# A change to a kernel

A Trainium2 kernel in raw Bass for eight cores. Each change is traced through the code before it is run; then its result is given, and at the end why.

## The inputs

From the reference program:

~~~python
D_MODEL = 1024
BATCH = 4
SEQ = 4096
DEPTH = 1
CTX_LEN = 256
GRID_W = 64
HG_HEADS = 8
HG_HEAD_DIM = 128
HG_WIDTH = HG_HEADS * HG_HEAD_DIM
CONV_WIDTH = 1024
CONV_K = 3
MIX_WIDTH = HG_WIDTH + CONV_WIDTH
HG_COLS = 5 * HG_WIDTH
CONV_COLS = 4 * CONV_WIDTH
IN_COLS = HG_COLS + CONV_COLS
CHUNK = 64
EPS = 1e-6
def setup_inputs(seed: int = 0) -> dict:
    key = jax.random.key(seed)
    ks = jax.random.split(key, 13)
    f32 = jnp.float32
    x = jax.random.normal(ks[0], (BATCH, SEQ, D_MODEL), f32)
    c = jax.random.normal(ks[1], (BATCH, D_MODEL), f32)
    ctx = jax.random.normal(ks[2], (BATCH, CTX_LEN, D_MODEL), f32)
    c_ctx = jax.random.normal(ks[3], (D_MODEL,), f32)
    norm_w = 1.0 + 0.02 * jax.random.normal(ks[4], (DEPTH, D_MODEL), f32)
    w_ada = 0.5 * D_MODEL ** -0.5 * jax.random.normal(ks[5], (DEPTH, D_MODEL, 3 * D_MODEL), f32)
    b_ada = 0.02 * jax.random.normal(ks[6], (DEPTH, 3 * D_MODEL), f32)
    w_in = D_MODEL ** -0.5 * jax.random.normal(ks[7], (DEPTH, D_MODEL, IN_COLS), f32)
    hg_lb_logits = 0.1 * jax.random.normal(ks[8], (2, DEPTH + 1, HG_WIDTH), f32)
    hg_onorm_w = 1.0 + 0.02 * jax.random.normal(ks[9], (DEPTH, HG_HEAD_DIM), f32)
    conv_w = CONV_K ** -0.5 * jax.random.normal(ks[10], (DEPTH, CONV_K, CONV_WIDTH), f32)
    w_out = MIX_WIDTH ** -0.5 * jax.random.normal(ks[11], (DEPTH, MIX_WIDTH, D_MODEL), f32)
    final_norm_w = 1.0 + 0.02 * jax.random.normal(ks[12], (D_MODEL,), f32)
    return {'x': x, 'c': c, 'ctx': ctx, 'c_ctx': c_ctx, 'norm_w': norm_w, 'w_ada': w_ada,
            'b_ada': b_ada, 'w_in': w_in, 'hg_lb_logits': hg_lb_logits, 'hg_onorm_w': hg_onorm_w,
            'conv_w': conv_w, 'w_out': w_out, 'final_norm_w': final_norm_w}
~~~

## The kernel

This version passes the check below. Parts that the changes do not touch are left out, as marked.

~~~python
import numpy as np
from contextlib import ExitStack
import concourse.bass as bass
import concourse.mybir as mybir
from concourse.bass_utils import run_bass_kernel_spmd
F32 = mybir.dt.float32
BF16 = mybir.dt.bfloat16
AF = mybir.ActivationFunctionType
ALU = mybir.AluOpType
EPS = 1e-6
class Cfg:
    def __init__(self, D=1024, NH=8, NCC=8, T_OWN=2048, T_PRE=2048, T_CTX=256, GRID_W=64):
        self.D, self.NH, self.NCC = D, NH, NCC
        self.T_OWN, self.T_PRE, self.T_CTX, self.GRID_W = T_OWN, T_PRE, T_CTX, GRID_W
        self.KD = D // 128
        self.NM = NH + NCC
        self.HALF = min(512, D)
        self.NHALF = D // self.HALF
FULL = Cfg()
def build(cfg):
    D, NH, NCC, KD, NM = cfg.D, cfg.NH, cfg.NCC, cfg.KD, cfg.NM
    T_OWN, T_PRE, T_CTX = cfg.T_OWN, cfg.T_PRE, cfg.T_CTX
    HALF, NHALF = cfg.HALF, cfg.NHALF
    NBO, NBP = T_OWN // 512, T_PRE // 512
    NCO, NCX = T_OWN // 128, T_CTX // 128
    GW = cfg.GRID_W
    nc = bass.Bass("TRN2", target_bir_lowering=False)
    dt = lambda n, s, k="ExternalInput": nc.dram_tensor(n, s, F32, kind=k).ap()
    x_pre, x_own, x_ctx = dt("x_pre", [T_PRE, D]), dt("x_own", [T_OWN, D]), dt("x_ctx", [T_CTX, D])
    cvec_d = dt("cvec", [128, KD * 2])
    wss_d = dt("w_ss", [KD, 128, 2 * D])
# ... lines 32 to 44 left out
    out_d = dt("out", [T_OWN, D], "ExternalOutput")
    pe, act, dve, pool, sp = nc.tensor, nc.scalar, nc.vector, nc.gpsimd, nc.sync
    with ExitStack() as es:
        names = """d_lbl d_misc d_fw d_c d_ss0 d_ss1 d_ss2 d_ss3 d_ga d_gb d_x0 d_x1 d_x2 d_x3 d_x4 d_x5 d_x6 d_x7
            d_pa0 d_pa1 d_pa2 d_pa3 d_pa4 d_pa5 d_pa6 d_pa7 d_zb
            d_wh0 d_wh1 d_wc0 d_wc1 d_wo0 d_wo1 d_wo2 d_wo3 d_xr0 d_xr1 d_xr2 d_out0 d_out1 d_out2
            g_const g_ones v_lb a_lb a_c v_c p_ada a_row v_row p_mT v_mod a_sqx a_ln a_rstd g_xs p_xT a_ev v_ev
            p_z a_sg p_v v_v a_f v_E g_cy v_kh p_kT v_kt p_P v_S v_rep p_ga v_gate
            p_gt p_g p_z0 p_z1 p_q p_h p_v2 p_cg p_one p_bg p_kT2 p_PF p_PG p_AT p_o p_out
            a_sgt a_sgg a_kt a_s0 a_s1 a_ln2 a_q a_hs a_sq a_v a_rF a_rG a_ep a_en a_rl a_rs a_fsq a_fln a_frs
            v_k v_c1 v_c2 v_t2 v_t3 v_sil v_fin v_UF v_UG v_m v_sc2 v_mr v_sF v_sG v_u v_yt v_ot
            g_bb g_q g_yc g_SF g_SG g_y g_acc g_yx""".split()
        S = {n: es.enter_context(nc.semaphore(n)) for n in names}
        sb = lambda st, n, s, d=F32: st.enter_context(nc.sbuf_tensor("s_" + n, s, d))
# ... lines 59 to 74 left out
        pb = [es.enter_context(nc.psum_tensor(f"pb{i}", [128, 512], F32)) for i in range(8)]
        stP = ExitStack()
        NXT = 8
        xt = [sb(stP, f"xt{i}", [128, D]) for i in range(NXT)]
# ... lines 79 to 81 left out
        W = sb(stP, "W", [128, 4 * 2 * D])
        junk = sb(stP, "junk", [128, D], BF16)
# ... lines 84 to 87 left out
        wss = [W[:, i * 2 * D:(i + 1) * 2 * D] for i in range(4)]
# ... lines 89 to 94 left out
        preps = [("pre", 3), ("pre", 2), ("own", 3), ("pre", 1), ("own", 2), ("pre", 0), ("own", 1), ("ctx", 0), ("own", 0)]
        NPREP = len(preps)
        prep_tiles = [NCX if k == "ctx" else 4 for k, b in preps]
        tile0 = [sum(prep_tiles[:p]) for p in range(NPREP)]
        NT = sum(prep_tiles)
        prep_of = [p for p in range(NPREP) for i in range(prep_tiles[p])]
        ssq = sb(stP, "ssq", [128, NT]); rstd = sb(stP, "rstd", [128, NT])
        prep_of_pre = {b: p for p, (k, b) in enumerate(preps) if k == "pre"}
        P_CTX = [p for p, (k, b) in enumerate(preps) if k == "ctx"][0]
        def hT_dest(p, j):
            kind, b = preps[p]
            if kind == "own":
                return hT_own[:, b, j, :]
            return hTc[:, j, :] if kind == "ctx" else hTp[(NBP - 1 - b) % 2][:, j, :]
# ... lines 109 to 111 left out
        NJ = len(jobs)
        NJP = NBP * NH
        def vidx(n):
            return n if n < NJP else NJP + (n - NJP) // 2
        def last_job(i):
            return i if i < NJP else NJP + 2 * (i - NJP) + 1
        def xT_groups(n):
            if n >= NJP:
                return []
            g, i = n // 4, n % 4
            return [(g + 1, 2 * i), (g + 1, 2 * i + 1)]
        def consts_pool(e):
            def step(inst):
                return inst.then_inc(S["g_const"], 1)
            step(e.memset(ident_f[:], 0.0))
            e.wait_ge(S["g_const"], 1)
            step(e.affine_select(out=ident_f[:], in_=ident_f[:], pattern=[[-1, 128]], compare_op=ALU.not_equal,
                                 fill=1.0, base=0, channel_multiplier=1))
            e.wait_ge(S["g_const"], 2)
            step(e.tensor_copy(out=ident_b[:], in_=ident_f[:]))
            step(e.memset(maskA, 1.0))
            step(e.memset(maskB, 1.0))
            step(e.memset(scanmask[:], 1.0))
            step(e.memset(ones_b[:], 1.0))
            e.wait_ge(S["g_const"], 7)
            step(e.affine_select(out=maskA, in_=maskA, pattern=[[1, 128]], compare_op=ALU.is_ge,
                                 fill=0.0, base=0, channel_multiplier=-1))
            step(e.affine_select(out=maskB, in_=maskB, pattern=[[-1, 128]], compare_op=ALU.is_ge,
                                 fill=0.0, base=0, channel_multiplier=1))
            step(e.memset(scanmask[:].rearrange("p (c t) -> p c t", t=65)[:, :, 0:1], 0.0))
        first = [pb[6], pb[7], pb[0], pb[1], pb[3], pb[4], pb[5], pb[6]]
        mrow = W[0:2, 0:2 * D]
        def stageP_sp(e):
            e.dma_start(out=cv[:].rearrange("p a b -> p (a b)"), in_=cvec_d[:, :]).then_inc(S["d_c"], 16)
            def load_ss(c):
                if c >= 4:
                    e.wait_ge(S["p_ada"], c - 3)
                e.dma_start(out=wss[c % 4], in_=wss_d[c, :, :]).then_inc(S[f"d_ss{c % 4}"], 16)
            def load_xt(xi):
                p = prep_of[xi]
                kind, b = preps[p]
                xd = {"pre": x_pre, "own": x_own, "ctx": x_ctx}[kind]
                row = (4 * b + xi - tile0[p]) * 128
                if xi >= NXT:
                    e.wait_ge(S["p_xT"], KD * (prep_of[xi - NXT] + 1))
                e.dma_start(out=xt[xi % NXT][:], in_=xd[row:row + 128, :]).then_inc(S[f"d_x{xi % NXT}"], 16)
            load_ss(0)
            load_ss(1)
            load_ss(2)
            load_ss(3)
            e.dma_start(out=lbl[:].rearrange("p a b c -> p (a b c)"), in_=lbl_d[:, :]).then_inc(S["d_lbl"], 16)
            e.dma_start(out=onw[:], in_=onw_d[:, :]).then_inc(S["d_misc"], 16)
            e.dma_start(out=convw[:].rearrange("p a b -> p (a b)"), in_=convw_d[:, :]).then_inc(S["d_misc"], 16)
            e.dma_start(out=normw[:], in_=normw_d[:, :]).then_inc(S["d_misc"], 16)
            e.dma_start(out=badafm[:], in_=badafm_d[:, :]).then_inc(S["d_misc"], 16)
            for xi in range(4):
                load_xt(xi)
            for c in range(4, KD):
                load_ss(c)
            e.dma_start(out=gate_bc[:], in_=badag_d[:, :]).then_inc(S["d_gb"], 16)
            for xi in range(4, NT):
                load_xt(xi)
        def job_keysT(e, n):
            h, d, hT, N, k, own = jobs[n]
            tb = pb[3][:, :].bitcast(BF16)
            e.wait_ge(S["v_kh"], n + 1)
            if n > 0:
                e.wait_ge(S["v_kt"], n)
            for i in range(N // 128):
                tr = e.transpose(out=tb[:, i * 128:(i + 1) * 128], in_=khat[n % 3][:, i * 128:(i + 1) * 128], identity=ident_b[:])
            tr.then_inc(S["p_kT"], 1)
        def job_outer(e, n):
            h, d, hT, N, k, own = jobs[n]
            e.wait_ge(S["v_kt"], n + 1)
            e.wait_ge(S["v_v"], vidx(n) + 1)
            bank = pb[(4 if d == 0 else 6) + h // 4]
            for i in range(N // 128):
                opens = i == 0 and h % 4 == 0 and (d == 1 or k == 0)
                closes = i == N // 128 - 1 and k == NBP and h % 4 == 3
                mm = e.matmul(bank[:, (h % 4) * 128:(h % 4 + 1) * 128], lhsT=kts[n % 2][:, i, :], rhs=vt[vidx(n) % 3][:, i, :],
                              start=opens, stop=closes)
            mm.then_inc(S["p_P"], 1)
        def stageP_pe(e):
            def xT(p, j, bank):
                G = prep_tiles[p]
                for i in range(G):
                    tr = e.transpose(out=bank[:, i * 128:(i + 1) * 128], in_=xt[(tile0[p] + i) % NXT][:, j * 128:(j + 1) * 128],
                                     identity=ident_f[:])
                tr.then_inc(S["p_xT"], 1)
            def ada(c):
                e.wait_ge(S[f"d_ss{c % 4}"], 16 * (c // 4 + 1))
                for g in range(4):
                    mm = e.matmul(pb[2 + g][0:2, :], lhsT=sc2[:, c, :], rhs=wss[c % 4][:, g * 512:(g + 1) * 512],
                                  start=(c == 0), stop=(c == KD - 1))
                mm.then_inc(S["p_ada"], 1)
            def rows_to_columns():
                for col in range(2 * KD):
                    g = col // 4
                    e.wait_ge(S["a_row" if g % 2 == 0 else "v_row"], g // 2 + 1)
                    tr = e.transpose(out=pb[2][:, 2 * col:2 * col + 2], in_=mrow[:, col * 128:(col + 1) * 128], identity=ident_f[0:2, 0:2])
                tr.then_inc(S["p_mT"], 1)
            e.wait_ge(S["v_c"], 1)
            for c in range(KD - 2):
                ada(c)
            e.wait_ge(S["g_xs"], 4)
            e.wait_ge(S["g_const"], 3)
            for j in range(4):
                xT(0, j, first[j])
            ada(KD - 2)
            ada(KD - 1)
            rows_to_columns()
            for j in range(4, 7):
                xT(0, j, first[j])
            e.wait_ge(S["a_ev"], 1)
            xT(0, 7, first[7])
            for n in range(NJ):
                h, d, hT, N, k, own = jobs[n]
                if k == 0:
                    e.wait_ge(S[f"d_pa{h}"], 16)
                if k < NBP and h == 0:
                    e.wait_ge(S["a_ev"], 4 * (prep_of_pre[NBP - 1 - k] + 1))
                    e.wait_ge(S["v_ev"], 4 * (prep_of_pre[NBP - 1 - k] + 1))
                if n == NJP:
                    e.wait_ge(S["a_ev"], 4 * NPREP)
                    e.wait_ge(S["v_ev"], 4 * NPREP)
                    e.wait_ge(S["d_zb"], 16)
                if n >= 2:
                    e.wait_ge(S["a_sg"], n - 1)
                for j in range(KD):
                    mm = e.matmul(pb[n % 2][:, 0:N], lhsT=wpa[:, h, 0, j, :] if d == 0 else wzb[:, h, j, :], rhs=hT[:, j, 0:N],
                                  start=(j == 0), stop=(j == KD - 1))
                mm.then_inc(S["p_z"], 1)
                if n >= 3:
                    job_outer(e, n - 3)
                for p, j in xT_groups(n):
                    if j == 0:
                        e.wait_ge(S["g_xs"], tile0[p] + prep_tiles[p])
                    if j % 2 == 0:
                        e.wait_ge(S["a_ev"], 4 * p + j // 2)
                    else:
                        e.wait_ge(S["v_ev"], 4 * p + j // 2)
                    xT(p, j, pb[6 + j % 2])
                if own:
# ... lines 255 to 263 left out
        def evict_args(p, j):
            which = 1 if preps[p][0] == "ctx" else 0
            return which, prep_tiles[p] * 128
        def stageP_act(e):
            def squares(p, i):
                xi = tile0[p] + i
                e.wait_ge(S[f"d_x{xi % NXT}"], 16 * (xi // NXT + 1))
                if xi > 0:
                    e.wait_ge(S["a_sqx"], xi)
                e.activation(out=junk[:], in_=xt[xi % NXT][:], func=AF.Square, accum_out=ssq[:, xi:xi + 1]).then_inc(S["a_sqx"], 1)
            def rstds(p):
                c0, c1 = tile0[p], tile0[p] + prep_tiles[p]
                e.wait_ge(S["a_sqx"], c1)
                e.activation(out=rstd[:, c0:c1], in_=ssq[:, c0:c1], func=AF.Ln, scale=1.0 / D, bias=EPS).then_inc(S["a_ln"], 1)
                e.wait_ge(S["a_ln"], p + 1)
                e.activation(out=rstd[:, c0:c1], in_=rstd[:, c0:c1], func=AF.Exp, scale=-0.5).then_inc(S["a_rstd"], 1)
            def evict(p, j, bank):
                which, N = evict_args(p, j)
                e.wait_ge(S["p_xT"], KD * p + j + 1)
                e.activation(out=hT_dest(p, j), in_=bank[:, 0:N], func=AF.Identity,
                             scale=gvec[:, j, which:which + 1], bias=modsb[:, j, which:which + 1]).then_inc(S["a_ev"], 1)
            e.wait_ge(S["d_c"], 16)
            e.activation(out=csg[:], in_=cv[:], func=AF.Sigmoid).then_inc(S["a_c"], 1)
            e.wait_ge(S["v_lb"], 1)
            e.activation(out=oml[:], in_=lbd[:], func=AF.Sigmoid, scale=-1.0).then_inc(S["a_lb"], 1)
            for i in range(4):
                squares(0, i)
            rstds(0)
            for i in range(4):
                squares(1, i)
            rstds(1)
            e.wait_ge(S["p_ada"], KD)
            for g in (0, 2):
                e.activation(out=mrow[:, g * 512:(g + 1) * 512], in_=pb[2 + g][0:2, :], func=AF.Copy).then_inc(S["a_row"], 1)
            e.wait_ge(S["v_mod"], 2)
            for j in range(0, KD, 2):
                evict(0, j, first[j])
            e.wait_ge(S["v_lb"], 2)
            e.wait_ge(S["g_ones"], 5)
            for n in range(NJ):
                h, d, hT, N, k, own = jobs[n]
                e.wait_ge(S["p_z"], n + 1)
                if n >= 2:
                    e.wait_ge(S["v_kh"], n - 1)
                    e.wait_ge(S["v_E"], n - 1)
                    if n - 2 < NJP:
                        e.wait_ge(S["g_cy"], n - 1)
                e.activation(out=sgp[n % 2][:, 0:N], in_=pb[n % 2][:, 0:N], func=AF.Sigmoid, scale=-1.0).then_inc(S["a_sg"], 1)
                e.wait_ge(S["a_sg"], n + 1)
                f0 = 1 if d == 1 else 513 - N
                e.activation(out=fp[n % 2][:, f0:f0 + N], in_=sgp[n % 2][:, 0:N], func=AF.Identity,
                             scale=noml[:, d, h:h + 1], bias=1.0).then_inc(S["a_f"], 1)
                for p, j in xT_groups(n):
                    if j % 2 == 0:
                        evict(p, j, pb[6])
                g, i = n // 4, n % 4
                if g + 2 < NPREP:
                    if i in (1, 2):
                        for x in range(2 * i - 2, min(2 * i, prep_tiles[g + 2])):
                            squares(g + 2, x)
                    if i == 2:
                        rstds(g + 2)
        def stageP_dve(e):
            def evict(p, j, bank):
                which, N = evict_args(p, j)
                e.wait_ge(S["p_xT"], KD * p + j + 1)
                e.tensor_scalar(out=hT_dest(p, j), in0=bank[:, 0:N], scalar1=gvec[:, j, which:which + 1],
                                scalar2=modsb[:, j, which:which + 1], op0=ALU.mult, op1=ALU.add).then_inc(S["v_ev"], 1)
            def keys_copy(n):
                N = jobs[n][3]
                e.wait_ge(S["p_kT"], n + 1)
                if n >= 2:
                    e.wait_ge(S["p_P"], n - 1)
                e.tensor_copy(out=kts[n % 2][:, 0:N // 128, :],
                              in_=pb[3][:, :].bitcast(BF16)[:, 0:N].rearrange("p (a b) -> p a b", b=128)).then_inc(S["v_kt"], 1)
            def keys(n):
                h, d, hT, N, k, own = jobs[n]
                e.wait_ge(S["v_E"], n + 1)
                if n >= 3:
                    e.wait_ge(S["p_kT"], n - 2)
                e.scalar_tensor_tensor(out=khat[n % 3][:, 0:N], in0=sgp[n % 2][:, 0:N], scalar=oml[:, d, h:h + 1],
                                       in1=Ep[n % 2][:, 0:N], op0=ALU.mult, op1=ALU.mult).then_inc(S["v_kh"], 1)
            def scan(n):
                h, d, hT, N, k, own = jobs[n]
                e.wait_ge(S["a_f"], n + 1)
                if d == 0:
                    if 0 < k:
                        e.wait_ge(S["g_cy"], NH * (k - 1) + h + 1)
                    e.tensor_tensor_scan(out=Ep[n % 2][:, 0:N][:, ::-1], data0=fp[n % 2][:, 514 - N:514][:, ::-1], data1=ones512[:, 0:N],
                                         initial=carry[:, h:h + 1] if k > 0 else 1.0, op0=ALU.mult, op1=ALU.mult).then_inc(S["v_E"], 1)
                else:
                    e.tensor_tensor_scan(out=Ep[n % 2][:, 0:N], data0=fp[n % 2][:, 0:N], data1=ones512[:, 0:N], initial=1.0,
                                         op0=ALU.mult, op1=ALU.mult).then_inc(S["v_E"], 1)
            e.wait_ge(S["a_c"], 1)
            e.tensor_tensor(out=sc2[:], in0=cv[:], in1=csg[:], op=ALU.mult).then_inc(S["v_c"], 1)
            e.wait_ge(S["d_lbl"], 16)
            e.tensor_tensor(out=lbd[:], in0=lbl[:, :, 0, :], in1=lbl[:, :, 1, :], op=ALU.subtract).then_inc(S["v_lb"], 1)
            e.wait_ge(S["a_lb"], 1)
            e.tensor_scalar(out=noml[:], in0=oml[:], scalar1=-1.0, scalar2=None, op0=ALU.mult).then_inc(S["v_lb"], 1)
            e.wait_ge(S["p_ada"], KD)
            for g in (1, 3):
                e.tensor_copy(out=mrow[:, g * 512:(g + 1) * 512], in_=pb[2 + g][0:2, :]).then_inc(S["v_row"], 1)
            e.wait_ge(S["d_misc"], 64)
            e.wait_ge(S["p_mT"], 1)
            e.tensor_tensor(out=modsb[:], in0=pb[2][:, 0:4 * KD].rearrange("p (a b) -> p a b", b=2),
                            in1=badafm[:].rearrange("p (a o) -> p a o", o=1).to_broadcast([128, 2 * KD, 2]),
                            op=ALU.add).then_inc(S["v_mod"], 1)
            e.wait_ge(S["v_mod"], 1)
            e.scalar_tensor_tensor(out=gvec[:], in0=modsb[:, KD:2 * KD, :], scalar=1.0,
                                   in1=normw[:].rearrange("p (a o) -> p a o", o=1).to_broadcast([128, KD, 2]),
                                   op0=ALU.add, op1=ALU.mult).then_inc(S["v_mod"], 1)
            e.wait_ge(S["v_mod"], 2)
            for j in range(1, KD, 2):
                evict(0, j, first[j])
            e.wait_ge(S["g_ones"], 5)
            for n in range(NJ):
                h, d, hT, N, k, own = jobs[n]
# ... lines 381 to 389 left out
                if own:
                    i = vidx(n)
                    e.wait_ge(S["p_v"], i + 1)
                    if i >= 3:
                        e.wait_ge(S["p_P"], last_job(i - 3) + 1)
                    e.tensor_copy(out=vt[i % 3][:, 0:N // 128, :], in_=pb[2][:, 0:N].rearrange("p (a b) -> p a b", b=128)).then_inc(S["v_v"], 1)
            keys_copy(NJ - 3)
            scan(NJ - 1)
# ... lines 398 to 401 left out
            for d in range(2):
                for g in range(2):
                    e.tensor_copy(out=Sst[:, 8 * g:8 * g + 8, :].rearrange("p (h d) c -> p d h c", d=2)[:, d],
                                  in_=pb[4 + 2 * d + g][:, :].rearrange("p (h c) -> p h c", c=128)).then_inc(S["v_S"], 1)
        def stageP_pool(e):
            def load_pa(h):
                e.dma_start(out=wpa[:, h].rearrange("p a b c -> p (a b c)"), in_=wpa_d[h, :, :], max_dma_last_dim=4096).then_inc(S[f"d_pa{h}"], 16)
            def scale(p):
                e.wait_ge(S["a_rstd"], p + 1)
                for i in range(prep_tiles[p]):
                    xi = tile0[p] + i
                    e.tensor_scalar(out=xt[xi % NXT][:], in0=xt[xi % NXT][:], scalar1=rstd[:, xi:xi + 1], scalar2=0.0,
                                    op0=ALU.mult, op1=ALU.add).then_inc(S["g_xs"], 1)
            e.wait_ge(S["p_ada"], KD - 3)
            load_pa(0)
            scale(0)
            e.wait_ge(S["p_ada"], KD - 1)
            load_pa(1)
            scale(1)
            e.wait_ge(S["p_ada"], KD)
            load_pa(2)
            load_pa(3)
            e.memset(ones512, 1.0).then_inc(S["g_ones"], 1)
            for i in range(2):
                e.memset(fp[i][:, 0:1], 1.0).then_inc(S["g_ones"], 1)
                e.memset(fp[i][:, 513:514], 1.0).then_inc(S["g_ones"], 1)
            for n in range(NJP):
                h, d, hT, N, k, own = jobs[n]
                e.wait_ge(S["v_E"], n + 1)
                e.tensor_tensor(out=carry[:, h:h + 1], in0=Ep[n % 2][:, 0:1], in1=fp[n % 2][:, 1:2], op=ALU.mult).then_inc(S["g_cy"], 1)
                g, i = n // 4, n % 4
                if n + 4 < NH:
                    load_pa(n + 4)
                if n == 8:
                    e.dma_start(out=W[:, 4 * D:8 * D].bitcast(BF16), in_=wzb_d[:, :], max_dma_last_dim=4096).then_inc(S["d_zb"], 16)
                if i == 2 and g + 2 < NPREP:
                    scale(g + 2)
                if n == 12:
                    e.dma_start(out=wh[0][:], in_=whd_d[0, :, :], max_dma_last_dim=4096).then_inc(S["d_wh0"], 16)
                if n == 16:
# ... lines 442 to 446 left out
        def after_stageP(e):
            e.wait_ge(S["p_P"], NJ)
            e.wait_ge(S["a_ev"], 4 * NPREP)
            e.wait_ge(S["v_ev"], 4 * NPREP)
        stP.close()
        U1 = NH * NBO
# ... lines 453 to 456 left out
        BB = sb(es, "BB", [128, 2, 524])
        EP = sb(es, "EP", [128, 2, 512])
        EN = sb(es, "EN", [128, 2, 512])
# ... lines 460 to 470 left out
        UF = sb(es, "UF", [128, 2, 128]); UG = sb(es, "UG", [128, 3, 128])
# ... lines 472 to 474 left out
        PRJ = pb[0:4]
        KT = pb[4][:, :].bitcast(BF16)
        PP, AT, OO = pb[5], pb[6], pb[7]
        NS = U1 + 5
        NE = U1 + 1
        HB = 261
        def lf_view(k):
            return BB[:, k, 0:2 * HB + 2].rearrange("p (h s) -> p h s", s=HB + 1)[:, :, 0:260].rearrange("p h (c t) -> p h c t", t=65)[:, :, :, 0:64]
        def b_view(k, d):
            return BB[:, k, 1 - d:1 - d + 2 * HB].rearrange("p (h s) -> p h s", s=HB)[:, :, 0:260].rearrange("p h (c t) -> p h c t", t=65)[:, :, :, 0:64]
        def b_col(k, base):
            return BB[:, k, base:base + 260].rearrange("p (c t) -> p c t", t=65)[:, :, 0] if base + 260 <= 524 else \
                BB[:, k, base - 64:base + 196].rearrange("p (c t) -> p c t", t=65)[:, :, 64]
        def by_half(ap):
            return ap.rearrange("p (c h t) -> p h c t", h=2, t=64)
        def blk1(n):
            return n % 4 if (n // 4) % 2 else 3 - n % 4
        def blk2(t):
            return 3 - t % 4 if (t // 4) % 2 else t % 4
        def dF(hd):
            return 0 if hd % 2 else 1
        def unit_of(t):
            return 4 * (t // 4) + 3 - t % 4
        def order(d, b):
            return [4 * b + k for k in (range(4) if d == 0 else range(3, -1, -1))]
        ring, ring_at = [], {}
        for s in range(NS):
            n, m, t = s, s - 1, s - 4
            kinds = []
            if s < NE:
                P1, CV = n < U1, 0 <= m < U1
                kinds = [("gt", m)] * CV + [("g", n)] * P1 + [("z0", n)] * P1 + [("z1", n)] * P1 + [("q", n)] * P1 + \
                    [("h", m)] * CV + [("v", n)] * P1 + [("cg", m)] * CV + [("one", t)] * (t >= 0) + [("bg", m)] * CV
            else:
                for x in range(8):
                    kinds.append(("out", 8 * (s - NE) + x))
# ... lines 511 to 517 left out
        def bank_of(kind, i):
            return PRJ[ring_at[(kind, i)] % 4]
        def take_bank(e, kind, i):
            r = ring_at[(kind, i)]
            if r >= 4:
                was, idx = ring[r - 4]
                e.wait_ge(S[freed_by[was]], idx + 1)
            return PRJ[r % 4]
# ... lines 526 to 536 left out
        MORD = list(range(NH - 1)) + list(range(NH, NM)) + [NH - 1]
        wga = [ymixT[:, (4 + j) if j < 4 else (8 + j), :].bitcast(F32) for j in range(KD)]
        screp = ymixT[:, 11, :].bitcast(F32).rearrange("p (j c) -> p j c", j=KD)
        def stageC_pe(e):
            def gate_ada(j):
                for hf in range(NHALF):
                    mm = e.matmul((AT if hf == 0 else OO)[:, :], lhsT=screp[:, j, :], rhs=wga[j][:, hf * HALF:(hf + 1) * HALF],
                                  start=(j == 0), stop=(j == KD - 1))
                mm.then_inc(S["p_ga"], 1)
            def proj(kind, i, w, b):
                bank = take_bank(e, kind, i)
                for j in range(KD):
                    mm = e.matmul(bank[:, :], lhsT=w[:, j, :], rhs=hT_own[:, b, j, :], start=(j == 0), stop=(j == KD - 1))
                mm.then_inc(S["p_" + kind], 1)
# ... lines 551 to 564 left out
            def outer_G(n, t):
                e.wait_ge(S["a_kt"], t + 4)
                e.wait_ge(S["v_UF"], min(4 * n, 4 * U1))
                for x in range(4):
                    mm = e.matmul(PP[:, x * 128:(x + 1) * 128], lhsT=kt[:, x, :], rhs=vh[:, 4 * blk2(t) + x, :], start=True, stop=True)
                mm.then_inc(S["p_PG"], 1)
            def outer_F(n, t):
                e.wait_ge(S["a_kt"], n + 1)
                e.wait_ge(S["a_v"], n + 1)
                if t >= 0:
                    e.wait_ge(S["v_UG"], 4 * t + 4)
                if n > 0:
                    e.wait_ge(S["v_UF"], 4 * n)
                for x in range(4):
                    mm = e.matmul(PP[:, x * 128:(x + 1) * 128], lhsT=kt[:, 4 + x, :], rhs=vh[:, 4 * blk1(n) + x, :], start=True, stop=True)
                mm.then_inc(S["p_PF"], 1)
            def scores(t, p):
                e.wait_ge(S["v_k"], 2 * unit_of(t) + 2)
                e.wait_ge(S["g_q"], 2 * unit_of(t) + 2)
                if 2 * t + p > 0:
                    e.wait_ge(S["v_m"], 2 * t + p)
                for x in range(2):
                    c = 4 * blk2(t) + 2 * p + x
                    for d in range(2):
                        mm = e.matmul(AT[:, (2 * x + d) * 128:(2 * x + d + 1) * 128], lhsT=kh[:, d, c * 128:(c + 1) * 128],
                                      rhs=qh[:, d, c * 128:(c + 1) * 128], start=True, stop=True)
                mm.then_inc(S["p_AT"], 1)
            def heads_out(t):
                hd, dG = t // 4, 1 - dF(t // 4)
                e.wait_ge(S["v_m"], 2 * t + 2)
                e.wait_ge(S["g_SF"], 4 * (unit_of(t) + 1))
                if t > 0:
                    e.wait_ge(S["v_fin"], t)
                for k, c in enumerate(order(dG, blk2(t))):
                    x = c % 4
                    o = OO[:, x * 128:(x + 1) * 128]
                    cs = slice(c * 128, (c + 1) * 128)
                    e.matmul(o, lhsT=vh[:, c, :], rhs=am[:, x // 2, x % 2, 0, :], start=True, stop=False)
                    e.matmul(o, lhsT=vh[:, c, :], rhs=am[:, x // 2, x % 2, 1, :], start=False, stop=False)
                    e.matmul(o, lhsT=SpF[:, c, :], rhs=qh[:, 1 - dG, cs], start=False, stop=False)
                    e.wait_ge(S["g_SG"], 4 * t + k + 1)
                    mm = e.matmul(o, lhsT=SpG[:, k, :], rhs=qh[:, dG, cs], start=False, stop=True)
                mm.then_inc(S["p_o"], 1)
            def sumsq(t):
                bank = take_bank(e, "one", t)
                e.wait_ge(S["a_sq"], t + 1)
                e.matmul(bank[:, :], lhsT=ones_b[:], rhs=sq, start=True, stop=True).then_inc(S["p_one"], 1)
# ... lines 612 to 624 left out
            for s in range(NE):
# ... lines 626 to 670 left out
                    heads_out(t)
                if CV:
                    proj("cg", m, wv[:, 2], bm)
                if t >= 0:
                    sumsq(t)
                if CV:
                    proj("bg", m, wv[:, 1], bm)
                if 1 <= s <= 3:
                    if s == 1:
                        e.wait_ge(S["d_ga"], 16 * KD)
                        e.wait_ge(S["v_rep"], 1)
                        e.wait_ge(S["v_S"], 4)
# ... lines 683 to 712 left out
        def stageC_act(e):
            after_stageP(e)
            def keys_copy(s, n, t):
                e.wait_ge(S["p_kT2"], s)
                if n > 0 and s > 1:
                    e.wait_ge(S["p_PF"], min(n, U1))
                if t > 0:
                    e.wait_ge(S["p_PG"], t)
                lo, hi = (0 if t >= 0 else 4), (8 if n < U1 else 4)
                e.activation(out=kt[:, lo:hi, :], in_=KT[:, lo * 128:hi * 128].rearrange("p (a b) -> p a b", b=128), func=AF.Copy).then_inc(S["a_kt"], 1)
            def squares(t):
                e.wait_ge(S["p_o"], t + 1)
                if t > 0:
                    e.wait_ge(S["p_one"], t)
                e.wait_ge(S["g_yc"], min(t + 3, U1))
                e.activation(out=sq, in_=OO[:, :], func=AF.Square).then_inc(S["a_sq"], 1)
            def rstd_heads(t):
                e.wait_ge(S["p_one"], t + 1)
                if t > 0:
                    e.wait_ge(S["g_y"], t)
                e.activation(out=rs[:], in_=bank_of("one", t)[:, :], func=AF.Ln, scale=1.0 / 128, bias=EPS).then_inc(S["a_rl"], 1)
                e.wait_ge(S["a_rl"], t + 1)
                e.activation(out=rs[:], in_=rs[:], func=AF.Exp, scale=-0.5).then_inc(S["a_rs"], 1)
# ... lines 736 to 807 left out
            def rstd_rows(p):
                i, k = tiles[p], p % 3
                e.wait_ge(S["g_yx"], p + 1)
                if p == 0:
                    e.wait_ge(S["p_bg"], U1)
                e.activation(out=junk3, in_=yt[k], func=AF.Square, accum_out=fs[:, 0, p:p + 1]).then_inc(S["a_fsq"], 1)
                e.wait_ge(S["a_fsq"], p + 1)
                e.activation(out=fs[:, 1, p:p + 1], in_=fs[:, 0, p:p + 1], func=AF.Ln, scale=1.0 / D, bias=EPS).then_inc(S["a_fln"], 1)
                e.wait_ge(S["a_fln"], p + 1)
                e.activation(out=fs[:, 2, p:p + 1], in_=fs[:, 1, p:p + 1], func=AF.Exp, scale=-0.5).then_inc(S["a_frs"], 1)
# ... lines 818 to 865 left out
            def mask_scores(t, p):
                e.wait_ge(S["p_AT"], 2 * t + p + 1)
                if t > 0:
                    e.wait_ge(S["p_o"], t)
                e.tensor_tensor(out=am[:, p].rearrange("p x d c -> p x (d c)"), in0=AT[:, :].rearrange("p (x y) -> p x y", x=2),
                                in1=mask2[:].rearrange("p (o a) b -> p o (a b)", o=1).to_broadcast([128, 2, 256]),
                                op=ALU.mult).then_inc(S["v_m"], 1)
            def finish(t):
                e.wait_ge(S["a_rs"], t + 1)
                e.scalar_tensor_tensor(out=rs[:], in0=OO[:, :], scalar=onw[:, 0:1], in1=rs[:], op0=ALU.mult, op1=ALU.mult).then_inc(S["v_fin"], 1)
            def keys(n):
                hd = n // 4
                if n >= 4:
                    e.wait_ge(S["p_AT"], 2 * (n - 4) + 2)
                    e.wait_ge(S["p_kT2"], n)
                for k in range(2):
                    d = dF(hd) if k == 0 else 1 - dF(hd)
                    e.wait_ge(S["a_en"], 2 * n + k + 1)
                    e.scalar_tensor_tensor(out=kh[:, d, blk1(n) * 512:(blk1(n) + 1) * 512], in0=sg[:, k, :],
                                           scalar=oml[:, d, hd:hd + 1], in1=EP[:, k, :] if d == 1 else EN[:, k, :],
                                           op0=ALU.mult, op1=ALU.mult).then_inc(S["v_k"], 1)
# ... lines 887 to 890 left out
                e.tensor_tensor(out=cgt[m % 2][:], in0=bank_of("bg", m)[:, :], in1=cgt[m % 2][:], op=ALU.mult).then_inc(S["v_t3"], 1)
# ... lines 892 to 953 left out
                    e.tensor_tensor(out=u[:], in0=bank_of("cg", m)[:, :], in1=u[:], op=ALU.mult).then_inc(S["v_u"], 1)
                if P1:
                    keys(n)
            def gated(p, hf):
                q = 2 * p + hf
                e.wait_ge(S["p_out"], q + 1)
                if hf == 0 and p >= 3:
                    e.wait_ge(S["v_ot"], p - 2)
                e.tensor_tensor(out=yt[p % 3][:, hf * HALF:(hf + 1) * HALF], in0=bank_of("out", q)[:, 0:HALF],
                                in1=gate_bc[:, hf * HALF:(hf + 1) * HALF], op=ALU.mult).then_inc(S["v_yt"], 1)
            def scaled(p):
                if p == 0:
                    e.wait_ge(S["d_fw"], 16)
                if p < 3:
                    e.wait_ge(S["p_bg"], U1)
                e.wait_ge(S["a_frs"], p + 1)
                if p >= 3:
                    e.wait_ge(S[f"d_out{p % 3}"], 16 * (p // 3))
                e.scalar_tensor_tensor(out=ot[p % 3], in0=yt[p % 3], scalar=fs[:, 2, p:p + 1], in1=fw_bc,
                                       op0=ALU.mult, op1=ALU.mult).then_inc(S["v_ot"], 1)
# ... lines 974 to 1005 left out
            def load_wh(hd):
                e.dma_start(out=wh[hd % 2][:], in_=whd_d[hd, :, :], max_dma_last_dim=4096).then_inc(S[f"d_wh{hd % 2}"], 16)
            def load_wc(cc):
                e.dma_start(out=wc[cc % 2][:], in_=wcv_d[cc, :, :], max_dma_last_dim=4096).then_inc(S[f"d_wc{cc % 2}"], 16)
            def load_wo(g):
                e.dma_start(out=wog[g], in_=wout_d[:, 4 * g * D:4 * (g + 1) * D], max_dma_last_dim=4096).then_inc(S[f"d_wo{g}"], 16)
# ... lines 1012 to 1038 left out
            def gate_out(t):
                hd, tk = t // 4, slice(blk2(t) * 512, (blk2(t) + 1) * 512)
                e.wait_ge(S["v_fin"], t + 1)
                e.tensor_tensor(out=ymixT[:, hd, tk], in0=rs[:], in1=ymixT[:, hd, tk], op=ALU.mult).then_inc(S["g_y"], 1)
            def conv_out(m):
                tk = slice(blk1(m) * 512, (blk1(m) + 1) * 512)
                e.wait_ge(S["v_t3"], m + 1)
                e.wait_ge(S["v_c2"], m + 1)
                e.tensor_tensor(out=ymixT[:, NH + m // 4, tk], in0=acc[:], in1=cgt[m % 2][:], op=ALU.mult).then_inc(S["g_yc"], 1)
            def queries(n):
                hd, b = n // 4, blk1(n)
                e.wait_ge(S["v_k"], 2 * n + 2)
                e.wait_ge(S["a_q"], n + 1)
                if n >= 4:
                    e.wait_ge(S["p_o"], n - 3)
                for k in range(2):
                    d = dF(hd) if k == 0 else 1 - dF(hd)
                    e.tensor_tensor(out=qh[:, d, b * 512:(b + 1) * 512], in0=qf[:],
                                    in1=EP[:, k, :] if d == 0 else EN[:, k, :], op=ALU.mult).then_inc(S["g_q"], 1)
# ... lines 1058 to 1092 left out
            def residual(p):
                e.wait_ge(S["v_yt"], 2 * p + 2)
                e.wait_ge(S[f"d_xr{p % 3}"], 16 * (p // 3 + 1))
                e.tensor_tensor(out=yt[p % 3], in0=yt[p % 3], in1=xr[p % 3], op=ALU.add).then_inc(S["g_yx"], 1)
# ... lines 1097 to 1117 left out
            def load_x(p):
                i = tiles[p]
                if p >= 3:
                    e.wait_ge(S["g_yx"], p - 2)
                elif p < 2:
                    e.wait_ge(S["p_bg"], U1 - 4)
                else:
                    e.wait_ge(S["g_q"], 2 * U1)
                e.dma_start(out=xr[p % 3], in_=x_own[i * 128:(i + 1) * 128, :]).then_inc(S[f"d_xr{p % 3}"], 16)
# ... lines 1127 to 1142 left out
def host_prep(cfg, inp, b, s, HGW, CW):
    D, NH, NCC, KD, NM = cfg.D, cfg.NH, cfg.NCC, cfg.KD, cfg.NM
# ... lines 1145 to 1178 left out
    def grp(off):
        return w[:, off:off + 128].reshape(KD, 128, 128).transpose(1, 0, 2)
# ... lines 1181 to 1200 left out
def assemble(cfg, results, B, SEQ):
    out = np.empty((B, SEQ, cfg.D), np.float32)
    for b in range(B):
        for s in range(2):
            r = results[b * 2 + s]["out"]
            if s == 0:
                out[b, :cfg.T_OWN] = r[::-1]
            else:
                out[b, cfg.T_PRE:] = r
    return out
_NC_CACHE = {}
def kernel(**inputs):
    cfg = FULL
    inp = {k: np.asarray(v) for k, v in inputs.items()}
    B, SEQ, _ = inp["x"].shape
    assert B * 2 == 8 and SEQ == cfg.T_OWN + cfg.T_PRE
    if "nc" not in _NC_CACHE:
        _NC_CACHE["nc"] = build(cfg)
    nc = _NC_CACHE["nc"]
    in_maps = [host_prep(cfg, inp, b, s, 1024, 1024) for b in range(B) for s in range(2)]
    res = run_bass_kernel_spmd(nc, in_maps, core_ids=list(range(8)))
    return assemble(cfg, res.results, B, SEQ)
~~~

## The check

Each version is built for the chip and then run in the instruction-level simulator with its race detector on. The run must end, and the outputs must be finite and agree with the reference within bounds. A version can fail by a data race, a semaphore race, a deadlock, NaN or inf, wrong values, a read of memory that it has not written, or a refusal by the build. The simulator fills memory that was never written with NaN and refuses most reads of bytes that still belong to an earlier tile.

## Change 1, to the kernel above

~~~diff
--- before.py
+++ after.py
@@ -45,10 +45,10 @@
     out_d = dt("out", [T_OWN, D], "ExternalOutput")
     pe, act, dve, pool, sp = nc.tensor, nc.scalar, nc.vector, nc.gpsimd, nc.sync
     with ExitStack() as es:
-        names = """d_lbl d_misc d_fw d_c d_ss0 d_ss1 d_ss2 d_ss3 d_ga d_gb d_x0 d_x1 d_x2 d_x3 d_x4 d_x5 d_x6 d_x7
+        names = """d_lbl d_misc d_fw d_c d_ss0 d_ss1 d_ss2 d_ss3 d_ga d_gb d_x0 d_x1 d_x2 d_x3 d_x4 d_x5 d_x6 d_x7 d_x8 d_x9 d_x10 d_x11 d_sa0 d_sa1 d_sa2 d_sa3
             d_pa0 d_pa1 d_pa2 d_pa3 d_pa4 d_pa5 d_pa6 d_pa7 d_zb
             d_wh0 d_wh1 d_wc0 d_wc1 d_wo0 d_wo1 d_wo2 d_wo3 d_xr0 d_xr1 d_xr2 d_out0 d_out1 d_out2
-            g_const g_ones v_lb a_lb a_c v_c p_ada a_row v_row p_mT v_mod a_sqx a_ln a_rstd g_xs p_xT a_ev v_ev
+            g_const g_ones v_lb a_lb a_c v_c p_ada v_row p_mT v_mod a_sqx a_ln a_rstd g_xs p_xT a_ev v_ev
             p_z a_sg p_v v_v a_f v_E g_cy v_kh p_kT v_kt p_P v_S v_rep p_ga v_gate
             p_gt p_g p_z0 p_z1 p_q p_h p_v2 p_cg p_one p_bg p_kT2 p_PF p_PG p_AT p_o p_out
             a_sgt a_sgg a_kt a_s0 a_s1 a_ln2 a_q a_hs a_sq a_v a_rF a_rG a_ep a_en a_rl a_rs a_fsq a_fln a_frs
@@ -98,6 +98,20 @@
         tile0 = [sum(prep_tiles[:p]) for p in range(NPREP)]
         NT = sum(prep_tiles)
         prep_of = [p for p in range(NPREP) for i in range(prep_tiles[p])]
+        homes = [xt[i][:] for i in range(NXT)] + [W[:, (4 + i) * D:(5 + i) * D] for i in range(4)]
+        set_of = {0: [0, 1, 2, 3], 1: [4, 5, 6, 7], 2: [8, 9, 10, 11], 3: [0, 1, 2, 3], 4: [4, 5, 6, 7], 5: [8, 9, 10, 11],
+                  6: [0, 1, 2, 3], 7: [4, 5], 8: [6, 7, 0, 1]}
+        home = [set_of[p][i] for p in range(NPREP) for i in range(prep_tiles[p])]
+        PREP_W = 5
+        nth_at = [home[:xi + 1].count(home[xi]) for xi in range(NT)]
+        last_at = [max([prep_of[y] for y in range(xi) if home[y] == home[xi]], default=-1) for xi in range(NT)]
+        xT_at = {p: 2 + 4 * (p - 1) if p < 8 else 28 for p in range(1, NPREP)}
+        sq_at = {}
+        for p in range(1, NPREP):
+            sq_at[p] = [xT_at[p] - 3 + i // 2 for i in range(prep_tiles[p])]
+        sq_at[7] = [xT_at[7] - 3] * 2
+        sq_at[8] = [25, 25, 27, 27]
+        rstd_at = {p: max(sq_at[p]) for p in sq_at}
         ssq = sb(stP, "ssq", [128, NT]); rstd = sb(stP, "rstd", [128, NT])
         prep_of_pre = {b: p for p, (k, b) in enumerate(preps) if k == "pre"}
         P_CTX = [p for p, (k, b) in enumerate(preps) if k == "ctx"][0]
@@ -116,10 +130,11 @@
         def last_job(i):
             return i if i < NJP else NJP + 2 * (i - NJP) + 1
         def xT_groups(n):
-            if n >= NJP:
-                return []
-            g, i = n // 4, n % 4
-            return [(g + 1, 2 * i), (g + 1, 2 * i + 1)]
+            out = []
+            for p in range(1, NPREP):
+                per = 4 if preps[p][0] == "ctx" else 2
+                out += [(p, j) for j in range(KD) if xT_at[p] + j // per == n]
+            return out
         def consts_pool(e):
             def step(inst):
                 return inst.then_inc(S["g_const"], 1)
@@ -139,33 +154,41 @@
             step(e.affine_select(out=maskB, in_=maskB, pattern=[[-1, 128]], compare_op=ALU.is_ge,
                                  fill=0.0, base=0, channel_multiplier=1))
             step(e.memset(scanmask[:].rearrange("p (c t) -> p c t", t=65)[:, :, 0:1], 0.0))
-        first = [pb[6], pb[7], pb[0], pb[1], pb[3], pb[4], pb[5], pb[6]]
+        first = [pb[0], pb[6], pb[1], pb[7], pb[3], pb[4], pb[5], pb[6]]
         mrow = W[0:2, 0:2 * D]
         def stageP_sp(e):
             e.dma_start(out=cv[:].rearrange("p a b -> p (a b)"), in_=cvec_d[:, :]).then_inc(S["d_c"], 16)
             def load_ss(c):
                 if c >= 4:
                     e.wait_ge(S["p_ada"], c - 3)
-                e.dma_start(out=wss[c % 4], in_=wss_d[c, :, :]).then_inc(S[f"d_ss{c % 4}"], 16)
+                if c == 0:
+                    for g in range(4):
+                        e.dma_start(out=wss[0][:, g * 512:(g + 1) * 512], in_=wss_d[0, :, g * 512:(g + 1) * 512]).then_inc(S[f"d_sa{g}"], 16)
+                else:
+                    e.dma_start(out=wss[c % 4], in_=wss_d[c, :, :]).then_inc(S[f"d_ss{c % 4}"], 16)
             def load_xt(xi):
                 p = prep_of[xi]
                 kind, b = preps[p]
                 xd = {"pre": x_pre, "own": x_own, "ctx": x_ctx}[kind]
                 row = (4 * b + xi - tile0[p]) * 128
-                if xi >= NXT:
-                    e.wait_ge(S["p_xT"], KD * (prep_of[xi - NXT] + 1))
-                e.dma_start(out=xt[xi % NXT][:], in_=xd[row:row + 128, :]).then_inc(S[f"d_x{xi % NXT}"], 16)
+                if last_at[xi] >= 0:
+                    e.wait_ge(S["p_xT"], KD * (last_at[xi] + 1))
+                elif home[xi] >= NXT:
+                    e.wait_ge(S["p_ada"], KD)
+                e.dma_start(out=homes[home[xi]], in_=xd[row:row + 128, :]).then_inc(S[f"d_x{home[xi]}"], 16)
             load_ss(0)
             load_ss(1)
             load_ss(2)
+            load_xt(0)
             load_ss(3)
             e.dma_start(out=lbl[:].rearrange("p a b c -> p (a b c)"), in_=lbl_d[:, :]).then_inc(S["d_lbl"], 16)
             e.dma_start(out=onw[:], in_=onw_d[:, :]).then_inc(S["d_misc"], 16)
             e.dma_start(out=convw[:].rearrange("p a b -> p (a b)"), in_=convw_d[:, :]).then_inc(S["d_misc"], 16)
             e.dma_start(out=normw[:], in_=normw_d[:, :]).then_inc(S["d_misc"], 16)
             e.dma_start(out=badafm[:], in_=badafm_d[:, :]).then_inc(S["d_misc"], 16)
-            for xi in range(4):
-                load_xt(xi)
+            load_xt(1)
+            load_xt(2)
+            load_xt(3)
             for c in range(4, KD):
                 load_ss(c)
             e.dma_start(out=gate_bc[:], in_=badag_d[:, :]).then_inc(S["d_gb"], 16)
@@ -195,40 +218,41 @@
             def xT(p, j, bank):
                 G = prep_tiles[p]
                 for i in range(G):
-                    tr = e.transpose(out=bank[:, i * 128:(i + 1) * 128], in_=xt[(tile0[p] + i) % NXT][:, j * 128:(j + 1) * 128],
+                    tr = e.transpose(out=bank[:, i * 128:(i + 1) * 128], in_=homes[home[tile0[p] + i]][:, j * 128:(j + 1) * 128],
                                      identity=ident_f[:])
                 tr.then_inc(S["p_xT"], 1)
             def ada(c):
-                e.wait_ge(S[f"d_ss{c % 4}"], 16 * (c // 4 + 1))
+                if c > 0:
+                    e.wait_ge(S[f"d_ss{c % 4}"], 16 * (c // 4 + (c % 4 > 0)))
                 for g in range(4):
+                    if c == 0:
+                        e.wait_ge(S[f"d_sa{g}"], 16)
                     mm = e.matmul(pb[2 + g][0:2, :], lhsT=sc2[:, c, :], rhs=wss[c % 4][:, g * 512:(g + 1) * 512],
                                   start=(c == 0), stop=(c == KD - 1))
                 mm.then_inc(S["p_ada"], 1)
             def rows_to_columns():
                 for col in range(2 * KD):
-                    g = col // 4
-                    e.wait_ge(S["a_row" if g % 2 == 0 else "v_row"], g // 2 + 1)
+                    if col % 4 == 0:
+                        e.wait_ge(S["v_row"], col // 4 + 1)
                     tr = e.transpose(out=pb[2][:, 2 * col:2 * col + 2], in_=mrow[:, col * 128:(col + 1) * 128], identity=ident_f[0:2, 0:2])
                 tr.then_inc(S["p_mT"], 1)
             e.wait_ge(S["v_c"], 1)
-            for c in range(KD - 2):
+            for c in range(KD):
                 ada(c)
             e.wait_ge(S["g_xs"], 4)
             e.wait_ge(S["g_const"], 3)
             for j in range(4):
                 xT(0, j, first[j])
-            ada(KD - 2)
-            ada(KD - 1)
             rows_to_columns()
             for j in range(4, 7):
                 xT(0, j, first[j])
-            e.wait_ge(S["a_ev"], 1)
+            e.wait_ge(S["v_ev"], 1)
             xT(0, 7, first[7])
             for n in range(NJ):
                 h, d, hT, N, k, own = jobs[n]
                 if k == 0:
                     e.wait_ge(S[f"d_pa{h}"], 16)
-                if k < NBP and h == 0:
+                if k < NBP and h == 0 and n > 0:
                     e.wait_ge(S["a_ev"], 4 * (prep_of_pre[NBP - 1 - k] + 1))
                     e.wait_ge(S["v_ev"], 4 * (prep_of_pre[NBP - 1 - k] + 1))
                 if n == NJP:
@@ -238,6 +262,8 @@
                 if n >= 2:
                     e.wait_ge(S["a_sg"], n - 1)
                 for j in range(KD):
+                    if n == 0:
+                        e.wait_ge(S["a_ev" if j % 2 == 0 else "v_ev"], j // 2 + 1)
                     mm = e.matmul(pb[n % 2][:, 0:N], lhsT=wpa[:, h, 0, j, :] if d == 0 else wzb[:, h, j, :], rhs=hT[:, j, 0:N],
                                   start=(j == 0), stop=(j == KD - 1))
                 mm.then_inc(S["p_z"], 1)
@@ -267,10 +293,10 @@
         def stageP_act(e):
             def squares(p, i):
                 xi = tile0[p] + i
-                e.wait_ge(S[f"d_x{xi % NXT}"], 16 * (xi // NXT + 1))
+                e.wait_ge(S[f"d_x{home[xi]}"], 16 * nth_at[xi])
                 if xi > 0:
                     e.wait_ge(S["a_sqx"], xi)
-                e.activation(out=junk[:], in_=xt[xi % NXT][:], func=AF.Square, accum_out=ssq[:, xi:xi + 1]).then_inc(S["a_sqx"], 1)
+                e.activation(out=junk[:], in_=homes[home[xi]], func=AF.Square, accum_out=ssq[:, xi:xi + 1]).then_inc(S["a_sqx"], 1)
             def rstds(p):
                 c0, c1 = tile0[p], tile0[p] + prep_tiles[p]
                 e.wait_ge(S["a_sqx"], c1)
@@ -289,15 +315,11 @@
             for i in range(4):
                 squares(0, i)
             rstds(0)
-            for i in range(4):
-                squares(1, i)
-            rstds(1)
-            e.wait_ge(S["p_ada"], KD)
-            for g in (0, 2):
-                e.activation(out=mrow[:, g * 512:(g + 1) * 512], in_=pb[2 + g][0:2, :], func=AF.Copy).then_inc(S["a_row"], 1)
             e.wait_ge(S["v_mod"], 2)
             for j in range(0, KD, 2):
                 evict(0, j, first[j])
+            for i in range(2):
+                squares(1, i)
             e.wait_ge(S["v_lb"], 2)
             e.wait_ge(S["g_ones"], 5)
             for n in range(NJ):
@@ -316,13 +338,12 @@
                 for p, j in xT_groups(n):
                     if j % 2 == 0:
                         evict(p, j, pb[6])
-                g, i = n // 4, n % 4
-                if g + 2 < NPREP:
-                    if i in (1, 2):
-                        for x in range(2 * i - 2, min(2 * i, prep_tiles[g + 2])):
-                            squares(g + 2, x)
-                    if i == 2:
-                        rstds(g + 2)
+                for p in range(1, NPREP):
+                    for x in range(prep_tiles[p]):
+                        if sq_at[p][x] == n:
+                            squares(p, x)
+                    if rstd_at[p] == n:
+                        rstds(p)
         def stageP_dve(e):
             def evict(p, j, bank):
                 which, N = evict_args(p, j)
@@ -361,7 +382,7 @@
             e.wait_ge(S["a_lb"], 1)
             e.tensor_scalar(out=noml[:], in0=oml[:], scalar1=-1.0, scalar2=None, op0=ALU.mult).then_inc(S["v_lb"], 1)
             e.wait_ge(S["p_ada"], KD)
-            for g in (1, 3):
+            for g in range(4):
                 e.tensor_copy(out=mrow[:, g * 512:(g + 1) * 512], in_=pb[2 + g][0:2, :]).then_inc(S["v_row"], 1)
             e.wait_ge(S["d_misc"], 64)
             e.wait_ge(S["p_mT"], 1)
@@ -410,17 +431,14 @@
                 e.wait_ge(S["a_rstd"], p + 1)
                 for i in range(prep_tiles[p]):
                     xi = tile0[p] + i
-                    e.tensor_scalar(out=xt[xi % NXT][:], in0=xt[xi % NXT][:], scalar1=rstd[:, xi:xi + 1], scalar2=0.0,
+                    e.tensor_scalar(out=homes[home[xi]], in0=homes[home[xi]], scalar1=rstd[:, xi:xi + 1], scalar2=0.0,
                                     op0=ALU.mult, op1=ALU.add).then_inc(S["g_xs"], 1)
-            e.wait_ge(S["p_ada"], KD - 3)
+            e.wait_ge(S["p_ada"], KD - 4)
             load_pa(0)
             scale(0)
-            e.wait_ge(S["p_ada"], KD - 1)
+            e.wait_ge(S["p_ada"], KD)
             load_pa(1)
-            scale(1)
-            e.wait_ge(S["p_ada"], KD)
             load_pa(2)
-            load_pa(3)
             e.memset(ones512, 1.0).then_inc(S["g_ones"], 1)
             for i in range(2):
                 e.memset(fp[i][:, 0:1], 1.0).then_inc(S["g_ones"], 1)
@@ -429,13 +447,14 @@
                 h, d, hT, N, k, own = jobs[n]
                 e.wait_ge(S["v_E"], n + 1)
                 e.tensor_tensor(out=carry[:, h:h + 1], in0=Ep[n % 2][:, 0:1], in1=fp[n % 2][:, 1:2], op=ALU.mult).then_inc(S["g_cy"], 1)
-                g, i = n // 4, n % 4
-                if n + 4 < NH:
-                    load_pa(n + 4)
-                if n == 8:
+                if n + 3 < NH:
+                    load_pa(n + 3)
+                if n == xT_at[PREP_W] + 5:
+                    e.wait_ge(S["p_xT"], KD * (PREP_W + 1))
                     e.dma_start(out=W[:, 4 * D:8 * D].bitcast(BF16), in_=wzb_d[:, :], max_dma_last_dim=4096).then_inc(S["d_zb"], 16)
-                if i == 2 and g + 2 < NPREP:
-                    scale(g + 2)
+                for p in range(1, NPREP):
+                    if rstd_at[p] == n:
+                        scale(p)
                 if n == 12:
                     e.dma_start(out=wh[0][:], in_=whd_d[0, :, :], max_dma_last_dim=4096).then_inc(S["d_wh0"], 16)
                 if n == 16:
@@ -504,7 +523,7 @@
             if s < NE:
                 P1, CV = n < U1, 0 <= m < U1
                 kinds = [("gt", m)] * CV + [("g", n)] * P1 + [("z0", n)] * P1 + [("z1", n)] * P1 + [("q", n)] * P1 + \
-                    [("h", m)] * CV + [("v", n)] * P1 + [("cg", m)] * CV + [("one", t)] * (t >= 0) + [("bg", m)] * CV
+                    [("h", m)] * CV + [("v", n)] * P1 + [("cg", m)] * CV + [("bg", m)] * CV + [("one", t)] * (t >= 0)
             else:
                 for x in range(8):
                     kinds.append(("out", 8 * (s - NE) + x))
@@ -671,10 +690,10 @@
                     heads_out(t)
                 if CV:
                     proj("cg", m, wv[:, 2], bm)
+                if CV:
+                    proj("bg", m, wv[:, 1], bm)
                 if t >= 0:
                     sumsq(t)
-                if CV:
-                    proj("bg", m, wv[:, 1], bm)
                 if 1 <= s <= 3:
                     if s == 1:
                         e.wait_ge(S["d_ga"], 16 * KD)
~~~

### Trace

**Step 1. Hunks in order.**
- Names: adds `d_x8`..`d_x11` and `d_sa0`..`d_sa3`, drops `a_row`; a net seven more semaphores.
- `homes`, `set_of`, `home`, `nth_at`, `last_at`, `xT_at`, `sq_at`, `rstd_at`: twelve x-tile slots, four of them in `W[:, 4D:8D]`, plus a static schedule.
- `xT_groups`: two j per job, four for the ctx prep.
- `first`: now pb0, pb6, pb1, pb7, pb3, pb4, pb5, pb6.
- `load_ss(0)`: four DMAs on `d_sa*`. `load_xt`: waits by `last_at` or `p_ada`.
- PE: all `ada` first; `rows_to_columns` waits `v_row` only; job 0 waits per j.
- ACT: the row copies go, squares and rstds are rescheduled. DVE: four row copies. Pool: scales, `load_pa` and the `wzb_d` load move.
- Stage C: `bg` and `one` swap in `kinds` and on PE.

**Step 2. ada waits.** Is the count right for c=4? `16 * (c // 4 + (c % 4 > 0))` gives 16 at c=4 on `d_ss0`, whose only increment is `load_ss(4)`. c=1 gives 16, c=5 gives 32, c=7 gives 32. For c=0, each g waits its own `d_sa{g}` at 16. `load_ss(4)` overwrites `wss[0]` after `p_ada` 1, when every piece has been consumed. This agrees.

**Step 3. mrow.** `mrow = W[0:2, 0:2D]` lies in `wss[0]`, last read by ada(4). DVE writes it after `p_ada` KD=8. PE at col 0, 4, 8, 12 waits `v_row` 1, 2, 3, 4. The transposes write pb2, and DVE's copy of pb2 is g=0, finished at `v_row` 1; later copies read pb3, pb4 and pb5. There is no bank conflict. No ACT wait on `p_ada` is lost: ACT next waits `v_mod` 2, which follows from `p_mT`.

**Step 4. first banks.** Ada holds pb2 to pb5, so j=0..3 go to pb0, pb6, pb1, pb7, all free. j=4..6 (pb3, pb4, pb5) follow `v_row` 4. j=7 returns to pb6, last used by j=1, which DVE evicts: `e.wait_ge(S["v_ev"], 1)` matches that engine. Job 0 writes pb0 after `a_ev` 1 (j=0 evicted from pb0). Job 1 writes pb1 after job 0 has waited `a_ev` 4 and `v_ev` 4. hT slice j is waited at `j // 2 + 1` on the engine that wrote it. xT(1,0) writes pb6 waiting only `a_ev` 4, yet j=7 of prep 0 was a DVE read; job 0's j=7 wait `v_ev` 4 covers it in PE order.

**Step 5. Slots.** Homes 0-3 serve preps 0, 3, 6; homes 4-7 preps 1, 4; homes 8-11 preps 2, 5; prep 7 takes 4, 5; prep 8 takes 6, 7, 0, 1. Load waits in SP order are `p_xT` 8 (prep 3), 16, 24, 32, 40 (prep 7), then 40, 40, 56, 56. They do not fall. First loads into 8-11 wait `p_ada` 8, so `wss[2]` and `wss[3]` have been read. `nth_at` for prep 8's home 0 is 4 (preps 0, 3, 6, 8), giving 64 on `d_x0`, equal to four loads. Squares read a slot before its scale, and the scale precedes xT through `g_xs`, so `p_xT` covers ACT and Pool as well.

**Step 6. wzb.** `xT_at[5] + 5` is 23. Pool then waits `p_xT` 48, the end of prep 5, issued at PE job 21. W's upper half has no later x tile. PE reads wzb from job 33 on, behind job 32's wait on `d_zb`. No cycle: job 21 does not depend on Pool's trip 23.

**Step 7. Order of squares and rstds.** sq_at: prep 1 [-1,-1,0,0]; prep 2 [3,3,4,4]; prep 6 [19,19,20,20]; prep 7 [23,23]; prep 8 [25,25,27,27]. The two at -1 are the pre-loop `squares(1, i)`. xi ascends, so `a_sqx` waits hold, and `a_ln` goes p by p. Middle trip: squares(5) at n=15 needs `p_xT` 24, done at PE job 9.

**Step 8. xT schedule.** Starts are 2, 6, 10, 14, 18, 22, 26, 28; prep 7 ends at 27 and prep 8 at 31, below NJP=32. The job waits at n=8, 16, 24 need preps 1, 3, 5, finished at 5, 13, 21. hTp[0] is rewritten by prep 3 at trips 10-13, after jobs 0-7 on the in-order PE. In trip 26, xT(7,2) waits `a_ev` 29, supplied by ACT's evict(7,0), and xT(7,3) waits `v_ev` 29, supplied by evict(7,1); each precedes the next evict on its engine.

**Step 9. Prep 8, the tight one.** `rstd_at[8]` is 27 and xT starts at 28. Pool's scale(8) follows `v_E` 28, that is scan(27). Does DVE reach scan(27) before an evict that needs scale(8)? The tail prints `keys_copy(NJ - 3)` then `scan(NJ - 1)`, so the loop's trip 28 holds keys_copy(25) and scan(27). An evict of (8,1) between those two would close a cycle. Those loop lines are partly left out in `stageP_dve`; the printed tail has the scan directly after the copy, and nothing printed puts an evict between. ACT trip 27 needs `d_x0` after `p_xT` 56 (PE job 25), and its evicts for prep 7 come before `squares(8, 2)`. Nothing printed blocks it.

**Step 10. Pool start.** `load_pa(n + 3)` at trips 0..4 loads heads 3..7; PE waits `d_pa{h}`. scale(1) at trip 0 waits `a_rstd` 2 (ACT trip 0) and `v_E` 1. PE needs `g_xs` 8 only at job 2. `g_ones` reaches 5 before Pool's loop, so neither ACT nor DVE is starved.

**Step 11. Later users of banks.** Keys use pb3 and outer products pb4/pb5 only after job 0's waits, so `first` has been drained. d=1 outer products in pb6/pb7 come after `n == NJP` has waited `a_ev` and `v_ev` 36.

**Step 12. Ring swap.** A full trip is gt, g, z0, z1, q, h, v, cg, bg, one. PE's printed order cg, bg, sumsq matches it. bg now takes q's bank and `one` takes h's; next trip z0 waits on bg and z1 on `one`. `take_bank` derives all of this from `ring`. Could `one` wait on h's consumer while that sits behind `rstd_heads`? `stageC_act` is partly left out; h is issued three entries before bg, and h feeds the u path, whose cg product precedes. Nothing printed makes a cycle. `p_bg` U1 now fires before sumsq(U1-4), but later sumsq calls follow it in either version, so that wait never covered `sq`. bg no longer waits on `a_sq`, which loosens PE.

**Step 13. Weighing.** Every changed count, bank and slot closes on printed lines. The riskiest new access is the prep 8 reload of homes 0 and 1, closed by `e.wait_ge(S["p_xT"], KD * (last_at[xi] + 1))` at 56. The residual doubt is a deadlock through scale(8) or the ring swap, on unprinted lines. The forecast is a pass.

Verdict before the run: it passes the check (chance of passing: 77 in 100).

### Result

The version passed the check. It also gave the right result on a Trainium2 chip.

## Why change 1 passed

A near version failed with a data race:

~~~text
PsumBankConflict: PSUM bank conflict (core 0): PE WRITE(pb0) and the earlier Activation READ(pb0) both use PSUM bank 0, partitions 0-31, and nothing orders them: the earlier instruction is Activation instruction #10 and engine PE is only synchronized with Activation instructions through #9.
Prior Instruction I-10115 : ACT Activation out=[dt.bfloat16@s_hTp0_set+1024:[[4096, 128], [1, 512]]] in=[dt.float32@pb0_set:[[512, 128], [1, 512]], dt.float32@s_modsb_set+4:[[32, 128], [1, 1]], dt.float32@s_gvec_set+4:[[16, 128], [1, 1]], 0] func=ActivationFunctionType.Identity  update:S[a_ev]++1
[cut]
~~~

From that version to this one:

~~~diff
--- before.py
+++ after.py
@@ -155,5 +155,5 @@
                                  fill=0.0, base=0, channel_multiplier=1))
             step(e.memset(scanmask[:].rearrange("p (c t) -> p c t", t=65)[:, :, 0:1], 0.0))
-        first = [pb[6], pb[7], pb[0], pb[1], pb[3], pb[4], pb[5], pb[6]]
+        first = [pb[0], pb[6], pb[1], pb[7], pb[3], pb[4], pb[5], pb[6]]
         mrow = W[0:2, 0:2 * D]
         def stageP_sp(e):
@@ -247,5 +247,5 @@
             for j in range(4, 7):
                 xT(0, j, first[j])
-            e.wait_ge(S["a_ev"], 1)
+            e.wait_ge(S["v_ev"], 1)
             xT(0, 7, first[7])
             for n in range(NJ):
~~~

Job 0 could most easily have broken. The change adds `and n > 0`, so job 0 no longer waits for `a_ev` 4 and `v_ev` 4 before its first matmul, as the old kernel did. It waits per slice: `e.wait_ge(S["a_ev" if j % 2 == 0 else "v_ev"], j // 2 + 1)`. Its first matmul therefore writes pb0 after `a_ev` 1, the eviction of j=0.

The near version put j=2 in pb0. ACT runs two activations, four squares, Ln and Exp, so the eviction of j=0 is #9 and j=2 is #10. The message names #10 reading pb0 (`s_hTp0_set+1024` is slice 2) and says PE is synchronized through #9. That is this pair.

Here `first` puts j=0 in pb0, so `a_ev` 1 frees it. Job 1's bank pb1 follows all of job 0's waits. Because pb6 now first holds j=1, a DVE read, `e.wait_ge(S["v_ev"], 1)` must guard its second use.

The rule, on the PSUM page and in the message: two engines on one bank and quadrant need an order.

The trace in hindsight. Step 4 decided it: "Job 0 writes pb0 after `a_ev` 1 (j=0 evicted from pb0)".

False, without effect on the outcome:
- Step 4, "waiting only `a_ev` 4": xT(1,0) also waits `g_xs` 8.
- Step 12, "that wait never covered `sq`": in the old kernel sumsq(U1-4) preceded the last bg on PE, so there `p_bg` U1 covered t=0 to 28; t=29 to 31 it did not.
- Step 13, "closes on printed lines": steps 9 and 12 rest on left-out lines, the DVE loop body and `freed_by`. It also named the prep 8 reload as riskiest, not pb0.

The pass settles that neither scale(8) nor the ring swap deadlocks in this program.

To carry over. When one wait for all evictions is split into waits per slice, check that the waits passed before the first matmul cover any eviction of its output bank, and that the waits passed before a reused bank is written, its own or earlier ones, cover the eviction by the engine that last read it.
